# A change to a kernel

A Trainium2 kernel in raw Bass. Each change is traced through the code before it is run; then its result is given, and at the end why.

## The inputs

From the reference program:

~~~python
D_MODEL = 1024
BATCH = 1
SEQ = 1024
DEPTH = 1
PLE_DIM = 256
EPS = 1e-6
GLA_HEADS = 4
GLA_DK = 64
GLA_DV = 128
GLA_RANK = 16
GLA_TAU = 16.0
GLA_CHUNK = 64
GLA_WIDTH = GLA_HEADS * GLA_DV
NSA_HEADS = 8
NSA_KV_HEADS = 2
NSA_GROUP = NSA_HEADS // NSA_KV_HEADS
NSA_DH = 64
NSA_WIDTH = NSA_HEADS * NSA_DH
NSA_KVW = NSA_KV_HEADS * NSA_DH
CMP_LEN = 32
CMP_STRIDE = 16
CMP_HIDDEN = 2 * NSA_DH
SLC_BLOCK = 64
SLC_TOPN = 16
WINDOW = 512
Q_BLOCK = 128
N_BRANCH = 3
ROPE_THETA = 500000.0
ROPE_DIM = NSA_DH // 4
MIX_WIDTH = GLA_WIDTH + NSA_WIDTH
SPLIT_SIZES = [
    GLA_HEADS * GLA_DK,
    GLA_HEADS * GLA_DK,
    GLA_WIDTH,
    GLA_RANK,
    GLA_WIDTH,
    NSA_WIDTH,
    NSA_KVW, NSA_KVW,
    NSA_KVW, NSA_KVW,
    NSA_KVW, NSA_KVW,
    NSA_HEADS * N_BRANCH,
    NSA_WIDTH,
]
IN_WIDTH = int(sum(SPLIT_SIZES))
SPLIT_POINTS = [int(v) for v in np.cumsum(SPLIT_SIZES)[:-1]]
kernel_name = "hymba_gla_nsa_sandwich_ple"
_drawn_inputs = setup_inputs
def setup_inputs(seed: int = 0) -> dict:
    key = jax.random.key(seed)
    ks = jax.random.split(key, 24)
    f32 = jnp.float32
    def nrm(k, shape, scale):
        return jax.random.normal(k, shape, f32) * scale
    def gain(k, shape):
        return 1.0 + 0.01 * jax.random.normal(k, shape, f32)
    L = DEPTH
    return {
        "x": nrm(ks[0], (BATCH, SEQ, D_MODEL), 1.0),
        "p": nrm(ks[1], (DEPTH, BATCH, SEQ, PLE_DIM), 1.0),
        "pre_norm": gain(ks[2], (L, D_MODEL)),
        "w_in": nrm(ks[3], (L, D_MODEL, IN_WIDTH), D_MODEL ** -0.5),
        "gla_a_up": nrm(ks[4], (L, GLA_RANK, GLA_HEADS * GLA_DK), GLA_RANK ** -0.5),
        "gla_a_bias": nrm(ks[5], (L, GLA_HEADS * GLA_DK), 0.1),
        "gla_out_norm": gain(ks[6], (L, GLA_DV)),
        "cmp_pos_k": nrm(ks[7], (L, CMP_LEN, NSA_DH), 0.02),
        "cmp_w1_k": nrm(ks[8], (L, CMP_LEN * NSA_DH, CMP_HIDDEN), (CMP_LEN * NSA_DH) ** -0.5),
        "cmp_w2_k": nrm(ks[9], (L, CMP_HIDDEN, NSA_DH), CMP_HIDDEN ** -0.5),
        "cmp_pos_v": nrm(ks[10], (L, CMP_LEN, NSA_DH), 0.02),
        "cmp_w1_v": nrm(ks[11], (L, CMP_LEN * NSA_DH, CMP_HIDDEN), (CMP_LEN * NSA_DH) ** -0.5),
        "cmp_w2_v": nrm(ks[12], (L, CMP_HIDDEN, NSA_DH), CMP_HIDDEN ** -0.5),
        "w_out": nrm(ks[13], (L, MIX_WIDTH, D_MODEL), MIX_WIDTH ** -0.5),
        "post_norm": gain(ks[14], (L, D_MODEL)),
        "ple_proj": nrm(ks[15], (L, PLE_DIM, D_MODEL), PLE_DIM ** -0.5),
        "ple_gate": nrm(ks[16], (L, D_MODEL, D_MODEL), D_MODEL ** -0.5),
        "ple_norm": gain(ks[17], (L, D_MODEL)),
    }
def setup_inputs(seed=0):
    import zlib
    import numpy as np
    out = dict(_drawn_inputs(seed))
    spreads = {}
    factors = {'pre_norm': 4.432,
     'gla_out_norm': 46.924,
     'cmp_pos_k': 90.107,
     'cmp_pos_v': 157.159,
     'post_norm': 124.55,
     'ple_norm': 200.0,
     'gla_a_bias': 2.776}
    for name, (base, spread) in spreads.items():
        noise = np.random.default_rng([zlib.crc32(name.encode()), seed]).standard_normal(out[name].shape)
        drawn = base * np.exp(spread * noise) if base else spread * noise
        out[name] = __import__('jax').numpy.asarray(drawn.astype(out[name].dtype))
    for name, factor in factors.items():
        out[name] = (out[name] * factor).astype(out[name].dtype)
    return out
~~~

## The kernel

This version passes the check below. Parts that the changes do not touch are left out, as marked.

~~~python
from contextlib import ExitStack
import numpy as np
import concourse.bass as bass
from concourse import mybir
F32 = mybir.dt.float32
F32R = mybir.dt.float32r
BF16 = mybir.dt.bfloat16
U16 = mybir.dt.uint16
U32 = mybir.dt.uint32
ALU = mybir.AluOpType
ACT = mybir.ActivationFunctionType
FREE = mybir.AxisListType.X
P = 128
SEQ, DM = 1024, 1024
NT = SEQ // P
KD = DM // P
EPS = 1e-6
GH, GDK, GDV, RANK = 4, 64, 128, 16
# ... lines 19 to 28 left out
GQ, GV_, GA, GZ_ = 0, 512, 1024, 1040
NQ_, NKC, NKS, NG_, NZ_ = 1552, 2064, 2320, 2832, 2856
# ... lines 31 to 34 left out
LOADS = ((0, 1), (1, 4), (4, 8))
# ... lines 36 to 41 left out
def shape_constants():
# ... lines 43 to 69 left out
    for n, z in enumerate(LEVELS):
# ... lines 71 to 79 left out
def build_program(nc, a):
    chunks = chunk_plan()
    cidx = {c[0]: i for i, c in enumerate(chunks)}
# ... lines 83 to 88 left out
    def region(kb):
        at = used[0]
        used[0] += int(kb * 1024)
        return at
    def sb(name, shape, dt, at):
        return nc.alloc_sbuf_tensor_at(name, shape, dt, offset=at)
# ... lines 95 to 102 left out
    XTh = sb("xT_hi", [P, KD, SEQ], F32R, R1)
    XTl = sb("xT_lo", [P, KD, SEQ], F32R, R1 + 32768)
# ... lines 105 to 117 left out
    AGR = sb("rank_w_raw", [P, KD, 304], F32, R7)
# ... lines 119 to 134 left out
    def sm(name, shape, dt=F32, size=4):
        n = size
        for s in shape[1:]:
            n *= s
        at = small[0]
        small[0] += (n + 31) // 32 * 32
        assert small[0] <= R8 + int(7.9 * 1024)
        return sb(name, shape, dt, at)
    CT = sm("consts", [P, C_END])
    gpre = sm("pre_gain", [P, KD])
# ... lines 145 to 154 left out
    SU = sm("exp_sum", [P, 4 * 48])
# ... lines 156 to 172 left out
    XB = [sb(f"gla_x{i}", [P, 2, SEQ], F32, at) for i, at in enumerate((R7, R7 + 8192, R6))]
# ... lines 174 to 215 left out
    PSUM = ctx.enter_context(nc.psum_tensor("psum", [P, 8, 512], F32))
# ... lines 217 to 228 left out
    s_ag = [sem(f"rank_w_in{i}") for i in range(len(LOADS))]
# ... lines 230 to 244 left out
    s_xhi = sem("xT_hi_made")
    s_xlo = sem("xT_lo_made")
# ... lines 247 to 374 left out
    def place(c, b):
        col, t = divmod(b, 4)
        return t + 4 * (chunks[c][0][2] == "B"), slice(512 * col, 512 * col + 512)
    used_count = []
    for c, k in piece:
        used_count.append((used_count[-1] if used_count else 0) + (c > 0 and k < final_piece(c)))
    def wait_used(eng, i):
        c, k = piece[i]
        if k < final_piece(c):
            eng.wait_ge(s_wused, used_count[i])
        elif k == chunks[c][2] - 1:
            eng.wait_ge(s_bank, bank0[c + 1])
        else:
            eng.wait_ge(s_bank, bank0[c] + 4)
    def normed(t):
        return TMP[:, t]
    def w_hi(i):
        if i < KD:
            return AGW[:, i, RHI:]
        if 0 <= i - piece0[cidx["woA"]] < 2:
            return WEh[i - piece0[cidx["woA"]]][:]
        late = i - (len(piece) - 2)
        return Wh[:, i % SPLIT] if late < 0 else WX[:, late, 0]
    def w_lo(i):
        if 0 <= i - piece0[cidx["woA"]] < 2:
            return WEl[i - piece0[cidx["woA"]]][:]
        late = i - (len(piece) - 2)
        return Wl[:, i % SPLIT] if late < 0 else WX[:, late, 1]
    def w_in(i):
        if 0 <= i - piece0[cidx["woA"]] < 2:
            return WE[i - piece0[cidx["woA"]]][:]
        return AGR[:, i] if i < KD else raw[:, i % RAW]
    def wait_loaded(eng, i):
        if i < KD:
            eng.wait_ge(s_ag[[lo <= i < hi for lo, hi in LOADS].index(True)], 48)
        else:
            eng.wait_ge(s_raw[i % RAW], 16 * ((i - KD) // RAW + 1))
    def turned_parts(u):
# ... lines 413 to 418 stand in the diff
    def gla_out(t, h):
        at = t % 2 * 256 + h // 2 * P
        return bank(t // 2 * 2 + h % 2)[:, at:at + P]
    def gla_out_tile(t):
        both = PSUM[:, t // 2 * 2:t // 2 * 2 + 2, t % 2 * 256:t % 2 * 256 + 256]
        return both.rearrange("p r (c v) -> p c r v", v=P)
    def gla_out_read(b):
        return b // 2 * 2 + 2
    def level_rows(lev):
        return P - LEVELS[lev] // 2 if LEVELS[lev] >= 32 else P
    def level_bank(lev, half, par):
        return 4 * (lev % 3 == 1 or lev == 6) + 2 * half + par
    qorder = ((3, 2, 4, 1, 5, 0, 6, 7), (7, 6, 0, 5, 1, 4, 2, 3))
    EARLY = 2
    TRING = 3
    steps = [(kv, qt, br) for kv in range(NKV) for qt in qorder[kv] for br in range(3)]
    def head_column(g):
        return (g % 2 * 2 + g // 2) * P
    def span(qt, br):
        if br == 0:
            return 0, NCMP
        n = qt + 1 if br == 1 else min(qt + 1, WT)
        return (qt + 1 - n) * P, n * P
    units = []
    first_unit = []
    for s, (kv, qt, br) in enumerate(steps):
        first_unit.append(len(units))
        units += [(s, i) for i in range(-(-span(qt, br)[1] // P))]
    first_unit.append(len(units))
    events, event_of = [], {}
    for s_, (kv_, qt_, br_) in enumerate(steps):
        for g_ in range(GRP if br_ else 1):
# ... lines 451 to 460 left out
    for e_, (s_, g_) in enumerate(events):
# ... lines 462 to 502 left out
    def attention_timeline():
        ops, after = {}, {}
# ... lines 505 to 533 left out
        for u, (kind, _, half) in enumerate(stacks):
# ... lines 535 to 557 left out
        for s, step in enumerate(steps):
# ... lines 559 to 584 left out
        for u, (s, i) in enumerate(units):
            j = s // 3
            few = steps[s][2] == 0
            if not few:
                ops["scale", u] = "G", 1038, s
                after["scale", u] = [("gates", s)]
            ops["turn", u] = "P", 380 if few else 600, s
            after["turn", u] = [("cscale", s) if few else ("scale", u), ("low", u - TRING), ("stack_lo", soon - 1)] + [("gate_z", 0)] * (u == 2)
# ... lines 593 to 632 left out
        kinds = ["z_turn", "z_hi", "z_lo", "wo_load", "wo_hi", "wo_lo", "wo_mm", "gla_rms", "gla_gate", "values", "half", "output", "gated", "low", "high", "turn", "gate", "gates", "cmax", "cexp", "csub", "cmask", "clow", "cscale", "scale",
# ... lines 634 to 637 left out
        hand = {"PV": 37, "PA": 36, "VP": 145, "AP": 145, "GP": 170, "AV": 32, "VA": 35, "VG": 80, "AG": 80, "GV": 60, "GA": 60, "GS": 60, "VS": 60, "PS": 60}
        after = {op: [d for d in after[op] if d in ops] for op in ops}
# ... lines 640 to 651 left out
        def lay(backwards, rank, weight):
# ... lines 653 to 658 left out
            while heads:
                best = None
                for kind, op in heads.items():
# ... lines 662 to 664 left out
                    at = max(free.get(eng, 0) - overlap.get(eng, 0), ready[op])
                    key = at + weight * rank[op], at
                    if best is None or key < best[0]:
                        best = key, kind
                (_, at), kind = best
                op = heads.pop(kind)
                eng = ops[op][0]
                free[eng] = end[op] = at + ops[op][1]
                line.append(op)
                for d in frees[op]:
                    pair = ops[d][0] + eng if backwards else eng + ops[d][0]
                    ready[d] = max(ready[d], end[op] + hand.get(pair, 0))
                    missing[d] -= 1
                if queue[kind]:
                    heads[kind] = kind, queue[kind].pop()
            return max(end.values()), end, line
        chance = np.random.default_rng(SEED)
        best = last = lay(False, {op: -rest[op] for op in ops}, 0.002)
        for _ in range(ROUNDS):
            scatter, weights = (0, 500, 1500, 4000)[chance.integers(4)], (0.01, 0.02, 0.05, 0.5)
            seen = last[1] if chance.random() < 0.5 else best[1]
            noise = dict(zip(ops, chance.normal(0, 1, len(ops)) * scatter))
            whole, back, _ = lay(True, {op: noise[op] - seen[op] for op in ops}, weights[chance.integers(4)])
            found = lay(False, {op: whole - back[op] for op in ops}, weights[chance.integers(4)])
            if found[0] < 1.003 * last[0]:
                last = found
            best = min(best, found, key=lambda x: x[0])
        line = best[2]
        return line
    timeline = attention_timeline()
    def probs(s):
        kv, qt, br = steps[s]
        if br == 2 and s // 3 < EARLY:
            return PSL[:, (s // 3) % 2, :, 512:1024]
        return (PCM, PSL, PWN)[br][:, (s // 3) % 2]
    block = ctx.enter_context(nc.Block())
    @block.sync
    def _(sp):
        sp.dma_start(CT[:], a["consts"]).then_inc(s_const, 16)
# ... lines 704 to 715 stand in the diff
            if i >= KD + RAW:
                sp.wait_ge(s_wlo, i - RAW + 1)
            dst, s_in = w_in(i), s_raw[i % RAW]
            if name in wide:
                k, half = divmod(k, 2)
            rows = slice(k * P, (k + 1) * P)
            w = a["w_in"][0]
            if name[:2] in ("wo", "pg", "pp"):
                w = {"wo": a["w_out"], "pg": a["ple_gate"], "pp": a["ple_proj"]}[name[:2]][0]
                col = 512 * half
            else:
                col = {"gqk": GQ, "gv": GV_, "kv3": NKS, "nq": NQ_, "gz": GZ_, "nzA": NZ_, "nzB": NZ_}[name]
            sp.dma_start(dst, w[rows, col:col + 512]).then_inc(s_in, 16)
        def even_keys(pair, half):
            cols = slice(half * 512, half * 512 + 512)
            sp.wait_ge(s_qlo, stacks.index(("k", pair, half)) + 1)
            for r in (slice(0, 64), slice(64, 128)):
                sp.dma_start(KT[r, 2 * pair, :, cols].bitcast(F32),
                             KT[0:64, 2 * pair + 1, :, cols].bitcast(F32)).then_inc(s_kcopy[pair][half], 16)
        def odd_keys(pair, half):
            cols = slice(half * 512, half * 512 + 512)
            sp.wait_ge(s_kcopy[pair][half], 32)
            sp.dma_start(KT[0:64, 2 * pair + 1, :, cols].bitcast(F32),
# ... lines 739 to 746 stand in the diff
        for row in (32, RHI + 32):
            sp.dma_start(GAU[row:row + RANK, :], a["gla_a_up"][0]).then_inc(s_gau, 16)
        sp.dma_start(GBI[:], a["gla_a_bias"][0].rearrange("(c p) -> p c", p=P),
                     allow_slow_non_contiguous=True).then_inc(s_gau, 16)
        for i in range(KD, KD + RAW):
            load_piece(i)
        sp.wait_ge(s_wlo, KD)
        for n, (w1, w2, pe) in enumerate((("cmp_w1_k", "cmp_w2_k", "cmp_pos_k"),
                                          ("cmp_w1_v", "cmp_w2_v", "cmp_pos_v"))):
            for l in range(16):
                sp.dma_start(W1[:, n, l], a[w1][0, l * P:(l + 1) * P, :]).then_inc(s_small, 16)
            sp.dma_start(W2[:, n], a[w2][0]).then_inc(s_small, 16)
            sp.dma_start(PB[:, n], a[pe][0].rearrange("(l a) d -> (a d) l", a=2),
                         allow_slow_non_contiguous=True).then_inc(s_small, 16)
        sp.dma_start(GGN[:], a["gla_out_norm"][0].partition_broadcast(P)).then_inc(s_small, 16)
        for i in range(KD + RAW, piece0[cidx["nzB"]] + RAW):
            load_piece(i)
            if i == piece0[cidx["gqk"]] + 6:
                sp.wait_ge(s_rt, 2)
                sp.dma_start(rrow, RT[0:1, :]).then_inc(s_rst, 16)
            if i == piece0[cidx["nzA"]] + 5:
                sp.wait_ge(s_o, NT)
                sp.wait_ge(s_rst, 16)
                sp.dma_start(RTZ[:], rrow[0].partition_broadcast(P)).then_inc(s_rtz, 16)
            if i == piece0[cidx["gv"]] + 4:
                sp.wait_ge(s_la, 4)
                sp.wait_ge(s_gtr, 1)
                sp.dma_start(GM[:], a["gla_masks"].rearrange("p (l j) -> p l j", j=P)).then_inc(s_gm, 16)
        for kind, n in timeline:
            if kind == "load":
                load_piece(piece0[cidx["nzB"]] + n)
            elif kind == "wo_load":
# ... lines 779 to 785 left out
            elif kind == "odd_keys":
                odd_keys(n % 2, n // 2)
        for i in range(piece0[cidx["woA"]] + 2, len(piece)):
            if i < piece0[cidx["woA"]] + 2 + RAW:
                sp.wait_ge(s_pv, max(u for u in range(len(units)) if u % 4 == i % RAW) + 1)
            load_piece(i)
            n = i - piece0[cidx["woA"]] - RAW
            if n == 1:
                sp.wait_ge(s_pv, len(units))
                sp.dma_start(PR[:], a["p"][0, 0].rearrange("(t p) d -> p t d", p=P)).then_inc(s_pin, 16)
            if 0 < n <= NT:
                sp.dma_start(H[:, n - 1], a["x"][0, (n - 1) * P:n * P, :]).then_inc(s_h, 16)
            elif n == NT + 1:
                sp.dma_start(GPO[:], a["post_norm"][0].partition_broadcast(P)).then_inc(s_gn, 16)
                sp.dma_start(GPL[:], a["ple_norm"][0].partition_broadcast(P)).then_inc(s_gn, 16)
        for t in (4, 5):
            sp.wait_ge(s_hh, t + 1)
            sp.dma_start(a["out"][0, t * P:(t + 1) * P, :], H[:, t]).then_inc(s_oh, 16)
        for t in range(4):
            sp.wait_ge(s_eo, t + 1)
            sp.dma_start(a["out"][0, t * P:(t + 1) * P, :], H[:, t]).then_inc(s_out, 16)
        for n in range(4):
            t, cols = NT - 2 + n // 2, slice(n % 2 * 512, n % 2 * 512 + 512)
            sp.wait_ge(s_tf, n + 1)
            sp.dma_start(a["out"][0, t * P:(t + 1) * P, cols], H[:, t, cols]).then_inc(s_out, 16)
        sp.wait_ge(s_out, 16 * 8)
        sp.wait_ge(s_oh, 16 * 2)
        sp.wait_ge(s_acc, 16 * 2)
    @block.tensor
    def _(pe):
        pe.wait_ge(s_wu, 1)
        for _ in range(2):
            pe.matmul(bank(0)[:, 0:256], WU[:, 0:P], WU[:], start=True, stop=True)
# ... lines 819 to 825 stand in the diff
                    mm = pe.transpose(out[:, (t - lo) * P:(t - lo + 1) * P], XN[:, t, k * P:(k + 1) * P], ident)
            mm.then_inc(s_xtr, 1)
# ... lines 828 to 834 stand in the diff
            first, last = k == 0, k == KD - 1
            small = AGW[:, k, 0:RROWS]
            pe.matmul(out(0, RROWS), small, xh, start=first, stop=False)
            mm = pe.matmul(out(0, RROWS), small, xl, start=False, stop=last)
            if group and last:
                mm.then_inc(s_bank, 1)
            for m in (1, 2):
                wh = AGW[:, k, RROWS + P * (m - 1):RROWS + P * m]
                wl = AGL[:, k, P * (m - 1):P * m]
                pe.matmul(out(m, P), wh, xh, start=first, stop=False)
                pe.matmul(out(m, P), wh, xl, start=False, stop=False)
                mm = pe.matmul(out(m, P), wl, xh, start=False, stop=last)
                if group and last:
                    mm.then_inc(s_bank, 1)
        def rank_up(half, ct):
            pe.matmul(bank(2 * half + ct), GAU[0:RROWS, ct * P:(ct + 1) * P],
                      AG[0:RROWS, half * 512:half * 512 + 512],
                      start=True, stop=True).then_inc(s_la, 1)
        def keep_busy(n):
            for _ in range(n):
                pe.matmul(bank(0)[:, 0:256], ident, CT[:, 0:256], start=True, stop=True)
        pe.transpose(bank(1)[:, 0:KD], GPR[:], ident[0:KD, 0:KD]).then_inc(s_gptr, 1)
        keep_busy(3)
        for t in range(2):
            pe.wait_ge(s_x[t], 16)
            for u in range(4):
                for k, _, _, out in turned_parts(u):
                    mm = pe.transpose(out[:, t * P:(t + 1) * P], XN[:, t, k * P:(k + 1) * P], ident)
                if t:
                    mm.then_inc(s_xtr, 1)
        keep_busy(3)
        pe.wait_ge(s_padz, 1)
        for k in range(KD):
# ... lines 868 to 887 left out
        def project(name, tokens, ready=None, begin=0, first_order=None, between={}):
# ... lines 889 to 891 left out
            for k in range(kt):
# ... lines 893 to 895 left out
                kk, col = divmod(k, 2) if name in wide else (k, 0)
                first, final = kk == 0, k >= final_piece(c)
                xh, xl = tokens(kk)
                for b in range(4 * col, 4 * col + 4) if name in wide else range(banks):
# ... lines 900 to 905 left out
                    if moving:
                        lo, hi = cuts[b if name in gate_bank else b // 2]
                        ts = slice(0, 512) if name in gate_bank else slice(b % 2 * 512, b % 2 * 512 + 512)
                        ops = ((wh[:, lo:hi], xh[:, ts]), (wh[:, lo:hi], xl[:, ts]), (wl[:, lo:hi], xh[:, ts]))
                        out = bank(gate_bank[name][b] if name in gate_bank else b)[0:hi - lo, :]
# ... lines 911 to 915 left out
                    for n, (lhs, rhs) in enumerate(ops):
# ... lines 917 to 923 left out
        def xt(k):
            return XTh[:, k], XTl[:, k]
# ... lines 926 to 937 left out
        def diagonal(t):
# ... lines 939 to 941 left out
            for ct in range(2):
                at = t * GH + 2 * ct
                mm = pe.matmul(bank(7)[:, at:at + 64], QKP[:, ct, t * P:(t + 1) * P],
# ... lines 945 to 996 left out
        def decay_level(lev, chunk):
# ... lines 998 to 1000 left out
            for half in range(2):
# ... lines 1002 to 1006 left out
                for i in range(4):
                    t = 4 * half + i
                    for ct in range(2):
                        for par in range(2):
                            r, at = slice(64 * par, 64 * par + 64), (2 * i + ct) * 64
# ... lines 1012 to 1014 left out
                            mm = pe.matmul(bank(level_bank(lev, half, par))[0:m, at:at + 64], own[:, 0:m], later,
# ... lines 1016 to 1070 left out
        def gate_piece(k):
# ... lines 1072 to 1075 left out
            for b in range(4):
                at = gate_bank["nzB"][b]
                if k == 0 and at in gate_bank["nzA"]:
                    wait_read(pe, cidx["nzA"], gate_bank["nzA"].index(at))
                elif k == 0:
                    pe.wait_ge(s_oge, gla_out_read(at))
                out, cols = bank(at), slice(b * P, (b + 1) * P)
                pe.matmul(out, wh[:, cols], XTh[:, k, 512:1024], start=(k == 0), stop=False)
                pe.matmul(out, wh[:, cols], XTl[:, k, 512:1024], start=False, stop=False)
                mm = pe.matmul(out, wl[:, cols], XTh[:, k, 512:1024], start=False, stop=False)
            mm.then_inc(s_wused, 1)
        def gate_end(b):
            c = cidx["nzB"]
            out, cols = bank(gate_bank["nzB"][b]), slice(b * P, (b + 1) * P)
            for k in range(WHOLE, KD):
# ... lines 1091 to 1094 left out
                pe.matmul(out, wh[:, cols], XTh[:, k, 512:1024], start=False, stop=False)
                pe.matmul(out, wh[:, cols], XTl[:, k, 512:1024], start=False, stop=False)
                mm = pe.matmul(out, wl[:, cols], XTh[:, k, 512:1024], start=False, stop=(k == KD - 1))
# ... lines 1098 to 1161 left out
        def turn(u):
# ... lines 1163 to 1176 left out
            else:
                for g in range(GRP):
                    at = head_column(g)
                    mm = pe.transpose(out[:, at:at + P], probs(s)[:, g, i * P:i * P + P], ident)
# ... lines 1181 to 1230 left out
        def mixed(group):
            def tokens(k):
                if k < 4:
                    pe.wait_ge(s_mlo, 4 * group + k + 1)
# ... lines 1235 to 1252 left out
        def turn_h(group):
            pe.wait_ge(s_hh, 4 * group + 4)
            for k in range(KD):
                wait_read(pe, cidx["pgA" if group else "woB"], k)
                for i in range(4):
                    mm = pe.transpose(bank(k)[:, i * P:(i + 1) * P],
                                      H[:, 4 * group + i, k * P:(k + 1) * P], ident)
                mm.then_inc(s_htr, 1)
        def turned_h(group):
            def tokens(k):
                pe.wait_ge(s_hlo, KD * group + k + 1)
                return HTh[:, k], HTl[:, k]
            return tokens
        def turned_p(k):
            return pTh[:, k], pTl[:, k]
        turn_h(0)
        project("pgA", turned_h(0), lambda b: pe.wait_ge(s_hlo, b + 1))
        turn_h(1)
        project("ppA", turned_p, lambda b: pe.wait_ge(s_hlo, KD + b + 1))
        project("pgB", turned_h(1))
        c = cidx["ppB"]
        for t in range(4):
            for half, kk in ((0, 0), (0, 1), (1, 0), (1, 1)):
                i, b = piece0[c] + 2 * kk + half, 4 * half + t
                if kk == 0:
                    wait_read(pe, cidx["pgB"], b)
                pe.wait_ge(s_wlo, i + 1)
                ts = slice((4 + t) * P, (5 + t) * P)
                pe.matmul(bank(b), pTh[:, kk, ts], w_hi(i), start=(kk == 0), stop=False)
                pe.matmul(bank(b), pTh[:, kk, ts], w_lo(i), start=False, stop=False)
                mm = pe.matmul(bank(b), pTl[:, kk, ts], w_hi(i), start=False, stop=(kk == 1))
                if kk == 1:
                    mm.then_inc(s_bank, 1)
    @block.scalar
    def _(act):
        chain = [0]
        def link(ins):
# ... lines 1290 to 1295 stand in the diff
        act.activation(gpre[:], bank(1)[:, 0:KD], ACT.Copy).then_inc(s_gpre, 1)
        act.wait_ge(s_gpre, 1)
        def split_hi(i):
            c, k = piece[i]
            w = chunks[c][4]
            wait_loaded(act, i)
            if i >= KD + SPLIT and i < len(piece) - 2 and not 0 <= i - piece0[cidx["woA"]] < 2:
                own = 0 <= i - SPLIT - piece0[cidx["woA"]] < 2
                wait_used(act, i - SPLIT - 2 * own)
            act.activation(w_hi(i)[:, 0:w], w_in(i)[:, 0:w], ACT.Copy).then_inc(s_whi, 1)
# ... lines 1306 to 1313 stand in the diff
        for u in range(4):
            split_hi(u)
            take_hi(u)
        for u in range(4, KD):
            split_hi(u)
        for u in range(4, KD):
            take_hi(u)
        sum_squares(0)
        sum_squares(2)
        for u in range(KD, 2 * KD):
            take_hi(u)
        sum_squares(4)
        sum_squares(6)
        for k in range(SPLIT):
            split_hi(KD + k)
        for half in range(2):
            act.wait_ge(s_rrow, half + 1)
            act.activation(RT[:, half * 512:half * 512 + 512], bank(6 + half), ACT.Copy).then_inc(s_rt, 1)
        def read_out(c, banks=None):
            name = chunks[c][0]
            for b in banks or range(chunks[c][3]):
                ps, done = bank(b), bank0[c] + b + 1
                mine = reader(c, b) == "A"
                out = None
                if name in plain and mine:
                    act.wait_ge(s_bank, done)
                    scale = st[:, 2, b:b + 1] if name in ("gv", "nq") else 1.0
                    if name == "gv":
                        out = GV[:, b]
                    elif name == "nq":
                        act.wait_ge(s_kdec, 1)
                        out = NQ[:, b].rearrange("p h d -> p (h d)")
                    else:
                        t, cols = place(c, b)
                        out = MIX[:, t, cols]
                    act.activation(out, ps, ACT.Copy, scale=scale).then_inc(s_eva, 1)
                elif name == "kv3":
                    act.wait_ge(s_bank, done)
                    v = ps.rearrange("p (r w c) -> p r w c", r=2, w=2)
                    act.activation(KSW[:, b].rearrange("p (r c) d -> p r (c d)", r=2), v[:, :, 0], ACT.Copy,
                                   scale=st[:, 2, b:b + 1])
                    act.activation(VS[:, b, :, :, 0:DH], v[:, :, 1].rearrange("p r (c d) -> p r c d", c=2),
                                   ACT.Copy, scale=st[:, 2, b:b + 1]).then_inc(s_vhi, 1)
                elif name == "gz":
# ... lines 1358 to 1362 left out
                    act.activation(SG[:, b % 2], ps, ACT.Sigmoid, scale=st[:, 2, b:b + 1]).then_inc(s_sig, 1)
                elif name == "nzA":
                    gate_sigmoid(0, b)
                elif name in ("pgA", "pgB"):
                    act.wait_ge(s_bank, done)
                    t, cols = place(c, b)
                    act.activation(GATE[:, t, cols], ps, ACT.Sigmoid).then_inc(s_eva, 1)
# ... lines 1370 to 1377 left out
        def softplus(n):
# ... lines 1379 to 1383 left out
            if n == 1:
                act.activation(GLS[:], GLS[:], ACT.Exp, scale=-1.0).then_inc(s_soft, 1)
            else:
                act.activation(GLS[:], GLS[:], ACT.Ln, bias=1.0).then_inc(s_sp, 1)
        def decay_exponents(lev):
            z, x = LEVELS[lev], XB[lev % 3]
            act.wait_ge(s_dec_d, lev + 1)
            act.activation(halves(x, z, True), halves(x, z, True), ACT.Exp, scale=-1.0 / 16)
            act.activation(halves(x, z, False), halves(x, z, False), ACT.Exp, scale=1.0 / 16).then_inc(s_dec_e, 1)
        def decays_from_start():
            act.wait_ge(s_lv, 10)
            act.activation(XB[1][:], GB[:], ACT.Exp, scale=1.0 / 16).then_inc(s_dec_t, 1)
            act.activation(GBL[:], GB[:].rearrange("p c (t j) -> p c t j", j=P)[:, :, :, P - 1], ACT.Exp,
                           scale=1.0 / 16)
        def decays_to_end():
            act.wait_ge(s_ddk, 1)
            act.activation(XB[2][:], XB[2][:], ACT.Exp, scale=1.0 / 16).then_inc(s_dec_t, 1)
        def keys_to_tokens():
            act.wait_ge(s_qdec, 1)
            for w in range(4):
                act.wait_ge(s_kt, w + 1)
                act.activation(KTN[:, 2 * w:2 * w + 2].rearrange("p t c -> p (t c)"), bank(w),
                               ACT.Copy).then_inc(s_ktn, 1)
        def gla_outputs():
            for t in range(NT):
                act.wait_ge(s_o, t // 2 * 2 + 2)
                act.activation(GV[:, t].rearrange("p (c r v) -> p c r v", c=2, r=2), gla_out_tile(t),
                               ACT.Copy).then_inc(s_oge, 1)
# ... lines 1412 to 1430 left out
        act.activation(CB[:], bank(7)[:, 0:2], ACT.Copy).then_inc(s_cbr, 1)
# ... lines 1432 to 1442 left out
        for par in range(2):
            r = slice(64 * par, 64 * par + NCMP)
            ins = act.activation(VC[r, :, par, 0:DH], bank(5)[r, 0:P].rearrange("p (c d) -> p c d", c=2), ACT.Copy)
# ... lines 1446 to 1462 left out
        def stack_hi(u):
            kind, h, half = stacks[u]
            act.wait_ge(s_qtr, u + 1)
            cols, ps = slice(half * 512, half * 512 + 512), bank(stack_bank[u])
            if kind == "q":
                for par in range(2):
                    ins = act.activation(QS[0:64, 2 * h + par, cols], ps[64 * par:64 * par + 64], ACT.Copy)
            elif kind == "k":
                ins = act.activation(k_hi(2 * h + 1)[:, cols], ps, ACT.Copy)
            else:
                ins = act.activation(KC1[:, :, 0:NCMP], ps[:, 0:P].rearrange("p (c j) -> p c j", c=2)[:, :, 0:NCMP],
                                     ACT.Copy)
            ins.then_inc(s_qhi, 1)
        def exponent(n):
# ... lines 1477 to 1480 left out
            act.activation(probs(s)[:, g, 0:nk], probs(s)[:, g, 0:nk], ACT.Exp, bias=NM[:, n:n + 1],
                           scale=-1.0, accum_out=SU[:, n:n + 1]).then_inc(s_exp, 1)
        def compressed_low(s):
# ... lines 1484 to 1490 left out
            act.activation(probs(s)[:, :, 0:NCMP], low, ACT.Copy).then_inc(s_clow, 1)
        def compressed_exponent(s):
            act.wait_ge(s_csub, compressed_count(s))
            x = probs(s)[:, :, 0:NCMP]
            act.activation(x, x, ACT.Exp, scale=-1.0).then_inc(s_cexp, 1)
        def tile_hi(u):
# ... lines 1497 to 1505 left out
            act.activation(PTh[:, u % 4, 0:w], bank(4 + u % TRING)[:, 0:w], ACT.Copy).then_inc(s_phi, 1)
        def output_half(j):
# ... lines 1508 to 1510 left out
            act.activation(OB[:], bank(7)[64:128], ACT.Copy).then_inc(s_ob, 1)
        def z_hi(u):
            act.wait_ge(s_mtr, u + 1)
            act.activation(MGh[:, u % 4, u // 4 * 512:u // 4 * 512 + 512], bank(u % 4), ACT.Copy).then_inc(s_mhi, 1)
# ... lines 1515 to 1545 left out
        def turn_p():
            for u in range(4):
                act.wait_ge(s_ptr, u + 1)
                act.activation(pTh[:, u // 2, u % 2 * 512:u % 2 * 512 + 512], bank(4 + u),
                               ACT.Copy).then_inc(s_pphi, 1)
        def mix_squares(group):
            wait_chunk_read(act, cidx["wo" + "AB"[group]])
            for t in range(4 * group, 4 * group + 4):
                squares(MIX, t, st, s_hss)
        def turn_h(group):
            for k in range(KD):
                act.wait_ge(s_htr, KD * group + k + 1)
                act.activation(HTh[:, k, 512 * group:512 * group + 512], bank(k), ACT.Copy).then_inc(s_hhi, 1)
# ... lines 1559 to 1562 left out
        def split_nsa():
            act.wait_ge(s_nend, 2 * NT)
            for m in range(4):
                if m == 2:
                    wait_used(act, piece0[cidx["woA"]] + 1)
                act.activation(MNh[:, m], NZ[:, m], ACT.Copy).then_inc(s_nhi, 1)
# ... lines 1569 to 1575 left out
        for t in range(4):
            for half in range(2):
# ... lines 1578 to 1581 left out
                act.activation(SQ[:, t % 2, cols], GATE[:, 4 + t, cols], ACT.Square, scale=DM ** -0.5,
                               accum_out=st2[:, half, 4 + t:5 + t]).then_inc(s_tss, 1)
    @block.gpsimd
    def _(pool):
# ... lines 1586 to 1593 left out
        def x_rms(group):
            ts = slice(4 * group, 4 * group + 4)
# ... lines 1596 to 1598 left out
        def split_lo(i):
# ... lines 1600 to 1602 left out
            if i < KD:
                pool.tensor_tensor(AGW[:, i, 0:48], AGR[:, i, 0:48], AGW[:, i, RHI:RROWS].bitcast(F32), ALU.subtract)
                pool.tensor_tensor(AGL[:, i], AGR[:, i, 48:304], AGW[:, i, RROWS:].bitcast(F32),
                                   ALU.subtract).then_inc(s_wlo, 1)
                return
            pool.tensor_tensor(w_lo(i)[:, 0:w], w_in(i)[:, 0:w],
                               w_hi(i)[:, 0:w].bitcast(F32), ALU.subtract).then_inc(s_wlo, 1)
# ... lines 1610 to 1647 left out
        def compressed_less_max(s):
            x = probs(s)[:, :, 0:NCMP]
            pool.wait_ge(s_csum, compressed_count(s))
            pool.tensor_tensor(x, x, NM[:, GRP * s:GRP * s + GRP].unsqueeze(2).to_broadcast([P, GRP, NCMP]),
                               ALU.subtract).then_inc(s_csub, 1)
# ... lines 1653 to 1675 left out
        for kind, n in timeline:
# ... lines 1677 to 1698 left out
            elif kind == "scale":
# ... lines 1700 to 1707 left out
                    inverse_rms(stats[:, 1, ts], stats[:, 2, ts], stats[:, 0, ts], DM, 4, done)
        def last_rms(t):
            ts = slice(4 + t, 5 + t)
            pool.wait_ge(s_tss, 2 * t + 2)
            pool.tensor_scalar(st2[:, 1, ts], st2[:, 0, ts], st2[:, 1, ts], EPS, ALU.add, ALU.add).then_inc(s_mean, 1)
            mean_count[0] += 1
            pool.wait_ge(s_mean, mean_count[0])
            pool.tensor_tensor(st2[:, 2, ts], st2[:, 1, ts], CT[:, C_HALF:C_HALF + 1], ALU.pow).then_inc(s_tr, 1)
        def add_last(t):
            pool.wait_ge(s_to, t + 1)
            pool.wait_ge(s_oh, 16 * 2)
            pool.dma_start(a["out"][0, (4 + t) * P:(5 + t) * P, :], normed(t)[:], accum_op=ALU.add).then_inc(s_acc, 16)
        last_rms(0)
        last_rms(1)
        add_last(0)
        last_rms(2)
        add_last(1)
        last_rms(3)
    @block.vector
    def _(dve):
        chain = [0]
        def link(ins):
            chain[0] += 1
            ins.then_inc(s_d, 1)
            dve.wait_ge(s_d, chain[0])
        dve.memset(WU[:], 0.0).then_inc(s_wu, 1)
        dve.wait_ge(s_const, 32)
        def sum_squares(n):
            t = SUM_DVE[n]
            dve.wait_ge(s_x[t], 16)
            if n:
                dve.wait_ge(s_ssq_d, n)
# ... lines 1740 to 1751 stand in the diff
                              st[:, 2, 4 * half:4 * half + 4].unsqueeze(2).to_broadcast([P, 4, P]),
                              ALU.mult).then_inc(s_rdg, 1)
        dve.memset(AGW[:, :, 48:RHI].bitcast(F32), 0.0)
        dve.memset(GAU[:], 0.0).then_inc(s_padz, 1)
        dve.memset(VC[:].rearrange("p c r d -> p (c r d)").bitcast(F32), 0.0).then_inc(s_vcz, 1)
        for u in range(KD):
            take_lo(u)
        sum_squares(0)
        sum_squares(1)
        for u in range(KD, 2 * KD):
            take_lo(u)
        sum_squares(2)
        sum_squares(3)
        rms_diagonal(0)
        rms_diagonal(1)
        def read_out(c, banks=None):
            name = chunks[c][0]
            for b in banks or range(chunks[c][3]):
                ps, done = bank(b), bank0[c] + b + 1
                mine = reader(c, b) == "D"
                if not mine:
                    continue
                if name in plain:
                    dve.wait_ge(s_bank, done)
                    if name in ("gv", "nq"):
                        out = GV[:, b] if name == "gv" else NQ[:, b].rearrange("p h d -> p (h d)")
                        dve.tensor_scalar(out, ps, st[:, 2, b:b + 1], None, ALU.mult).then_inc(s_evd, 1)
                        continue
                    t, cols = place(c, b)
                    dve.tensor_copy(MIX[:, t, cols], ps).then_inc(s_evd, 1)
                elif name == "gqk":
                    dve.wait_ge(s_bank, done)
                    cols = slice(b % 2 * 512, b % 2 * 512 + 512)
                    dve.scalar_tensor_tensor(GQK[:, b // 2, cols], ps, GDK ** -0.5 if b < 4 else 1.0, RT[:, cols],
                                             ALU.mult, ALU.mult).then_inc(s_evd, 1)
                elif name == "kv3":
                    dve.wait_ge(s_vhi, b + 1)
                    v = ps.rearrange("p (r w c) -> p r w c", r=2, w=2)[:, :, 1]
                    for r in range(2):
                        ins = dve.scalar_tensor_tensor(VS[:, b, r, :, DH:P], v[:, r].rearrange("p (c d) -> p c d", c=2),
                                                       st[:, 2, b:b + 1], VS[:, b, r, :, 0:DH].bitcast(F32),
                                                       ALU.mult, ALU.subtract)
                    ins.then_inc(s_evd, 1)
                elif name == "ag":
# ... lines 1796 to 1799 left out
                    if m == 0:
                        dve.tensor_tensor(AG[0:RROWS, cols], ps[0:RROWS], RT[0:RROWS, cols],
                                          ALU.mult).then_inc(s_evd, 1)
                        continue
                    for kv in range(NKV):
                        r, blocks = slice(64 * kv, 64 * kv + 64), slice(half * 32, half * 32 + 32)
                        token = [x.rearrange("p (i e a) -> p a e i", e=CSTR // 2, a=2) for x in (ps[r], RT[r, cols])]
# ... lines 1807 to 1810 left out
                elif name == "gz":
                    dve.wait_ge(s_sig, b + 1)
                    dve.scalar_tensor_tensor(GZ[:, b], ps, st[:, 2, b:b + 1], SG[:, b % 2],
                                             ALU.mult, ALU.mult).then_inc(s_evd, 1)
                elif name in ("ppA", "ppB"):
# ... lines 1816 to 1818 left out
                    dve.tensor_tensor(g, ps, g, ALU.mult).then_inc(s_evd, 1)
        def rotate(x, cos, sin, n, tmp):
# ... lines 1821 to 1823 left out
            def like(t):
                size = 1
                for d in sh[1:]:
                    size *= d
                t = t[:, 0:size]
# ... lines 1829 to 1835 left out
            dve.tensor_tensor(x1, x1, t2, ALU.subtract)
# ... lines 1837 to 1847 left out
        def level_diff(lev):
# ... lines 1849 to 1852 left out
            dve.tensor_tensor(x[:].rearrange("p c (n z) -> p (c n) z", z=z), b2,
                              b2[:, :, z // 2 - 1:z // 2].to_broadcast([P, 2 * SEQ // z, z]),
                              ALU.subtract).then_inc(s_dec_d, 1)
# ... lines 1856 to 1902 left out
        for par in range(2):
            r = slice(64 * par, 64 * par + NCMP)
            ins = dve.tensor_tensor(VC[r, :, par, DH:P], bank(5)[r, 0:P].rearrange("p (c d) -> p c d", c=2),
                                    VC[r, :, par, 0:DH].bitcast(F32), ALU.subtract)
# ... lines 1907 to 1910 left out
        link(dve.scalar_tensor_tensor(GLZ[:], GLZ[:], 0.0, GLS[:], ALU.min, ALU.subtract))
# ... lines 1912 to 1943 left out
        dve.tensor_tensor(XB[2][:].rearrange("p c (t j) -> p (c t) j", j=P),
                          b3[:, :, P - 1:P].to_broadcast([P, 2 * NT, P]), b3, ALU.subtract).then_inc(s_ddk, 1)
# ... lines 1946 to 1993 left out
        def stack_lo(u):
            kind, h, half = stacks[u]
            dve.wait_ge(s_qhi, u + 1)
            cols, ps = slice(half * 512, half * 512 + 512), bank(stack_bank[u])
            if kind == "q":
                for par in range(2):
                    ins = dve.tensor_tensor(QS[64:128, 2 * h + par, cols], ps[64 * par:64 * par + 64],
                                            QS[0:64, 2 * h + par, cols].bitcast(F32), ALU.subtract)
            elif kind == "k":
                ins = dve.tensor_tensor(k_lo(2 * h + 1)[:, cols], ps, k_hi(2 * h + 1)[:, cols].bitcast(F32), ALU.subtract)
            else:
                for kc in (KC1, KC2):
                    dve.memset(kc[:, :, NCMP:NCMP + 1].bitcast(F32), 0.0)
                ins = dve.tensor_tensor(KC2[:, :, 0:NCMP],
                                        ps[:, 0:P].rearrange("p (c j) -> p c j", c=2)[:, :, 0:NCMP],
                                        KC1[:, :, 0:NCMP].bitcast(F32), ALU.subtract)
# ... lines 2010 to 2052 left out
        def tile_lo(u):
# ... lines 2054 to 2058 left out
            dve.tensor_tensor(PTl[:, u % 4, 0:w], bank(4 + u % TRING)[:, 0:w], PTh[:, u % 4, 0:w].bitcast(F32),
                              ALU.subtract).then_inc(s_plo, 1)
# ... lines 2061 to 2074 left out
        def z_lo(u):
            cols = slice(u // 4 * 512, u // 4 * 512 + 512)
            dve.wait_ge(s_mhi, u + 1)
            dve.tensor_tensor(MGl[:, u % 4, cols], bank(u % 4), MGh[:, u % 4, cols].bitcast(F32),
                              ALU.subtract).then_inc(s_mlo, 1)
# ... lines 2080 to 2096 left out
        for m in range(4):
            dve.wait_ge(s_nhi, m + 1)
            dve.tensor_tensor(MNl[:, m], NZ[:, m], MNh[:, m].bitcast(F32), ALU.subtract).then_inc(s_nlo, 1)
# ... lines 2100 to 2103 left out
        def make_h(group):
            dve.wait_ge(s_hr, group + 1)
            for t in range(4 * group, 4 * group + 4):
                add_normed(MIX, t, st, GPO, s_hh)
        def turn_h(group):
            for k in range(KD):
                cols = slice(group * 512, group * 512 + 512)
                dve.wait_ge(s_hhi, KD * group + k + 1)
                dve.tensor_tensor(HTl[:, k, cols], bank(k), HTh[:, k, cols].bitcast(F32),
                                  ALU.subtract).then_inc(s_hlo, 1)
        read_out(cidx["woA"])
        for u in range(4):
            cols = slice(u % 2 * 512, u % 2 * 512 + 512)
            dve.wait_ge(s_pphi, u + 1)
            dve.tensor_tensor(pTl[:, u // 2, cols], bank(4 + u), pTh[:, u // 2, cols].bitcast(F32),
                              ALU.subtract).then_inc(s_pplo, 1)
# ... lines 2120 to 2158 left out
_INS = ["x", "p", "pre_norm", "w_in", "gla_a_up", "gla_a_bias", "gla_out_norm", "cmp_pos_k", "cmp_w1_k",
# ... lines 2160 to 2177 left out
~~~

## The check

Each version is built for the chip and then run in the instruction-level simulator with its race detector on. The run must end, and the outputs must be finite and agree with the reference within bounds. A version can fail by a data race, a semaphore race, a deadlock, NaN or inf, wrong values, a read of memory that it has not written, or a refusal by the build. The simulator fills memory that was never written with NaN and refuses most reads of bytes that still belong to an earlier tile.

## Change 1, to the kernel above

~~~diff
--- before.py
+++ after.py
@@ -413,6 +413,8 @@
         lo, hi = GROUPS[min(u // 4, 2)]
         ks = [2 * (u % 4), 2 * (u % 4) + 1] if u < KD else [u - KD]
         return [(k, lo, hi, bank(3 + u % 5)[:, n * 256:n * 256 + (hi - lo) * P]) for n, k in enumerate(ks)]
+    def parts_done(u):
+        return 2 * min(u + 1, KD) + max(u + 1 - KD, 0)
     def halves(ap, z, first):
         v = ap.rearrange("p c (n z) -> p (c n) z", z=z)
         return v[:, :, 0:z // 2] if first else v[:, :, z // 2:z]
@@ -704,12 +706,6 @@
         sp.dma_start(GPR[:], a["pre_norm"][0].rearrange("(k p) -> k p", p=P)).then_inc(s_const, 16)
         def load_x(t):
             sp.dma_start(XN[:, t], a["x"][0, t * P:(t + 1) * P, :]).then_inc(s_x[t], 16)
-        def load_rank_pieces(n):
-            lo, hi = LOADS[n]
-            rows, w = slice(lo * P, hi * P), a["w_in"][0]
-            for at, col, size in ((0, NG_, 32), (32, GA, RANK), (48, NKC, 256)):
-                sp.dma_start(AGR[:, lo:hi, at:at + size],
-                             w[rows, col:col + size].rearrange("(k p) c -> p k c", p=P)).then_inc(s_ag[n], 16)
         def load_piece(i):
             c, k = piece[i]
             name = chunks[c][0]
@@ -739,8 +735,6 @@
                          KT[64:128, 2 * pair + 1, :, cols].bitcast(F32)).then_inc(s_kcopy[pair][half], 16)
         load_x(0)
         load_x(1)
-        for n in range(len(LOADS)):
-            load_rank_pieces(n)
         for t in range(2, NT):
             load_x(t)
         sp.wait_ge(s_padz, 1)
@@ -819,7 +813,7 @@
         pe.wait_ge(s_const, 32)
         def turn_x(u):
             if u >= 5:
-                pe.wait_ge(s_xlo, u - 4)
+                pe.wait_ge(s_xlo, parts_done(u - 5))
             for k, lo, hi, out in turned_parts(u):
                 for t in range(lo, hi):
                     pe.wait_ge(s_x[t], 16)
@@ -828,7 +822,7 @@
         def project_rank(group, k):
             lo, hi = GROUPS[group]
             pe.wait_ge(s_wlo, k + 1)
-            pe.wait_ge(s_xlo, 4 * group + k // 2 + 1 if group < 2 else 2 * KD)
+            pe.wait_ge(s_xlo, KD * group + k + 1 if group < 2 else parts_done(2 * KD - 1))
             xh, xl = XTh[:, k, lo * P:hi * P], XTl[:, k, lo * P:hi * P]
             def out(m, rows):
                 return bank(3 * (group == 2) + m)[0:rows, lo % 4 * P:lo % 4 * P + (hi - lo) * P]
@@ -1290,6 +1284,14 @@
             chain[0] += 1
             ins.then_inc(s_a, 1)
             act.wait_ge(s_a, chain[0])
+        def load_rank_pieces(n):
+            lo, hi = LOADS[n]
+            rows, w = slice(lo * P, hi * P), a["w_in"][0]
+            for at, col, size in ((0, NG_, 32), (32, GA, RANK), (48, NKC, 256)):
+                act.dma_start(AGR[:, lo:hi, at:at + size],
+                             w[rows, col:col + size].rearrange("(k p) c -> p k c", p=P)).then_inc(s_ag[n], 16)
+        for n in range(len(LOADS)):
+            load_rank_pieces(n)
         act.wait_ge(s_const, 32)
         act.activation(first_table[:], CT[:, C_ONE:C_ONE + 2], ACT.Copy)
         act.wait_ge(s_gptr, 1)
@@ -1306,8 +1308,7 @@
         def take_hi(u):
             act.wait_ge(s_xtr, u + 1)
             for k, lo, hi, ps in turned_parts(u):
-                ins = act.activation(XTh[:, k, lo * P:hi * P], ps, ACT.Copy, scale=gpre[:, k:k + 1])
-            ins.then_inc(s_xhi, 1)
+                act.activation(XTh[:, k, lo * P:hi * P], ps, ACT.Copy, scale=gpre[:, k:k + 1]).then_inc(s_xhi, 1)
         def sum_squares(t):
             act.wait_ge(s_x[t], 16)
             link(act.activation(DUMP[:, 0], XN[:, t], ACT.Square, accum_out=st[:, 0, t:t + 1]))
@@ -1740,12 +1741,11 @@
             dve.tensor_tensor_reduce(DUMP[:, 1], XN[:, t], XN[:, t], 1.0, 0.0,
                                      ALU.mult, ALU.add, st[:, 0, t:t + 1]).then_inc(s_ssq_d, 1)
         def take_lo(u):
-            dve.wait_ge(s_xhi, u + 1)
-            for k, lo, hi, ps in turned_parts(u):
+            for n, (k, lo, hi, ps) in enumerate(turned_parts(u)):
                 cols = slice(lo * P, hi * P)
-                ins = dve.scalar_tensor_tensor(XTl[:, k, cols], ps, gpre[:, k:k + 1], XTh[:, k, cols].bitcast(F32),
-                                               ALU.mult, ALU.subtract)
-            ins.then_inc(s_xlo, 1)
+                dve.wait_ge(s_xhi, parts_done(u - 1) + n + 1)
+                dve.scalar_tensor_tensor(XTl[:, k, cols], ps, gpre[:, k:k + 1], XTh[:, k, cols].bitcast(F32),
+                                         ALU.mult, ALU.subtract).then_inc(s_xlo, 1)
         def rms_diagonal(half):
             dve.wait_ge(s_rms, half + 1)
             dve.tensor_tensor(DR[:, half], ident.unsqueeze(1).to_broadcast([P, 4, P]),
~~~

### Trace

1. Hunks in order.
 - `parts_done(u)` is new and returns a count; it touches no memory.
 - On the sync queue, `load_rank_pieces` and its three calls go (`AGR`, `s_ag`).
 - `turn_x` waits `s_xlo` at `parts_done(u - 5)` (banks 3 to 7).
 - `project_rank` waits `s_xlo` at `KD * group + k + 1`, or `parts_done(2 * KD - 1)` for group 2.
 - On the scalar queue, `load_rank_pieces` reappears as `act.dma_start`, ahead of `act.wait_ge(s_const, 32)`.
 - `take_hi` increments `s_xhi` per part instead of per unit.
 - `take_lo` waits and increments per part (`s_xhi`, `s_xlo`).

2. The counts. `turned_parts(u)` gives two parts for u below `KD` = 8 and one from 8 to 15. By hand, `parts_done(-1)` = 2·0 + max(-8, 0) = 0, `parts_done(0)` = 2, `parts_done(3)` = 8, `parts_done(7)` = 16, `parts_done(8)` = 17, `parts_done(15)` = 24. `take_hi` runs u = 0..3, 4..7, 8..15 in order, so `s_xhi` ends at 8·2 + 8 = 24. `take_lo` runs 0..7, then 8..15, so `s_xlo` also ends at 24. Both are incremented by one engine, whose queue the Trainium skill's PSUM page calls strict FIFO.

3. `take_lo` waits. For u = 0 they are 1 and 2; for u = 4, `parts_done(3) + 1` = 9 and 10; for u = 8, `parts_done(7) + 1` = 17; for u = 15, 24. Each wait names the very activation that wrote `XTh[:, k, cols]`, which the DVE then subtracts. The SBUF data dependency is therefore complete.

4. `turn_x` reuse of banks. Unit u reuses `bank(3 + u % 5)` from u - 5. For u = 5 the wait is `parts_done(0)` = 2: both DVE parts of unit 0 are done. For u = 12 it is `parts_done(7)` = 16, all of unit 7. For u = 15 it is `parts_done(10)` = 19, unit 10. The scalar reads finish before the matching DVE reads by the `s_xhi` waits. Unit 4 uses bank 7 with no wait, and units 0 to 3 use banks 3 to 6, so nothing earlier lies there. No PE write overtakes a reader.

5. `project_rank`. Group 0, k = 0 waits 1, when part k = 0 exists; k = 1 waits 2; k = 7 waits 8. Group 1, k = 0 waits 9, the first part of unit 4; k = 7 waits 16. Group 2 waits 24, all parts, and writes banks 3 to 5 only after every reader of those banks has finished. Do other waits on `s_xlo` or `s_xhi` keep old values? None is printed; lines 868 to 887 are left out. A stale threshold on the PE after group 2 would be covered by the 24 already waited for. The diagonal products in banks 6 and 7 feed on `DR`, which the DVE makes after all of its `take_lo` calls in its own order.

6. The moved loads. Each `s_ag[n]` still gets three increments of 16, and `wait_loaded` asks for 48, the full total. The DMA page puts DMAs from ACT on the hardware path, with no cast and no transpose here, so the operands are legal. The three column ranges 0:32, 32:48 and 48:304 fill all 304 columns of `AGR` for `lo:hi` over 0..8, so nothing stays unwritten. The DMAs are issued before any scalar wait, so no cycle forms: `split_hi(0)` waits on loads already issued earlier on that same queue. `AGR` had no earlier writer in the printed code, and its removed sync position carried no wait with it. The sync queue's later `sp.wait_ge(s_padz, 1)` is unaffected.

7. Deadlock through the finer waits? The PE asks for `s_xlo` values no later than before; the DVE asks for `s_xhi` values no later than before; the scalar engine still waits `s_xtr` at u + 1 once per unit. Every new threshold is reached at or before the point where its old one was reached. No new cycle.

8. PSUM bank sharing between the scalar engine and the DVE. Both parts of a unit below 8 lie in one bank: `bank(3 + u % 5)[:, n * 256:...]`. For u = 0 that is bank 3, columns 0:256 and 256:512 (less if the group is narrower), all 128 partitions. Before the change, `ins.then_inc(s_xhi, 1)` fired after the second activation only, so the DVE touched bank 3 when the scalar engine was finished with it. Does any line still hold that?

9. Following it: the scalar engine finishes part 0 of unit 0 and raises `s_xhi` to 1, then goes straight on to part 1, a read of bank 3, with no wait between. The DVE, released by `dve.wait_ge(s_xhi, 1)`, starts `scalar_tensor_tensor` with `ps` in bank 3. Nothing orders these two reads: the scalar engine waits on nothing of the DVE's, and the DVE's wait for 2 comes only before its second part. They use different columns, but the same bank and all four quadrants.

10. Is a read against a read harmless? The Trainium skill's PSUM page says that two different engines on one bank and quadrant collide, "reads against reads included", that disjoint columns do not help, and that colliding readers mostly get wrong data. An activation of about 256 elements lasts hundreds of nanoseconds, so the overlap is likely in every unit 0 to 7 where the DVE is idle at release. Units 8 to 15 hold one part per bank, and there the DVE starts after the only scalar read.

11. Does the rest of the kernel treat a bank this way? `kv3` increments `s_vhi` only on the second scalar read of a bank, and the DVE waits for it. `gla_outputs` waits `s_o` at `t // 2 * 2 + 2`, for both tiles of a bank pair, before it reads either. In both, a bank is handed over whole, in line with the page's rule to guard by bank. The change breaks that for banks 3 to 7.

12. Weighing. Counts, loads, coverage and reuse all close. The one fault is the unordered pair of PSUM reads in units 0 to 7, first met at unit 0 in bank 3. It is a bank conflict with no ordering edge, and it is met before any output is compared. The remaining doubt is whether two reads of disjoint columns are reported at all; if not, the values come out right. The forecast is a failure as a PSUM bank conflict.

Verdict before the run: it fails with a data race (chance of passing: 35 in 100).

### Result

The version failed with a data race.

~~~text
PsumBankConflict: PSUM bank conflict (core 0): DVE READ(psum) and the earlier Activation READ(psum) both use PSUM bank 3, partitions 0-31, and nothing orders them: the earlier instruction is Activation instruction #14 and engine DVE is only synchronized with Activation instructions through #13.
Prior Instruction I-5942 : ACT Activation out=[dt.float32r@xT_hi_49_set+1024:[[8192, 128], [1, 256]]] in=[dt.float32@psum_set+1792:[[4096, 128], [1, 256]], 0, dt.float32@pre_gain_81_set+1:[[8, 128], [1, 1]], 0] func=ActivationFunctionType.Copy  update:S[xT_hi_made]++1
Current Instruction I-8490 : DVE TensorScalarPtr wait:S[xT_hi_made]>=1 out=[dt.float32r@xT_lo_50_set:[[8192, 128], [1, 256]]] in=[dt.float32@psum_set+1536:[[4096, 128], [1, 256]], dt.float32@pre_gain_81_set:[[8, 128], [1, 1]], dt.float32@xT_hi_49_set:[[8192, 128], [1, 256]]] op0=AluOpType.mult reverse0=False op1=AluOpType.subtract reverse1=False apply_transpose=False is_tensor_scalar_addr=False is_scalar_tensor_tensor=True is_tensor_tensor_scan=False negate_second_output=False  update:S[xT_lo_made]++1
~~~

## Trying a fix

Step 9 found it: Activation #14 reads `psum_set+1792`, part 1 of unit 0, while the DVE, ordered only through #13 by `wait:S[xT_hi_made]>=1`, reads `+1536`; both lie in bank 3. A repair must make the DVE wait for the unit's last scalar read.

~~~diff
--- before.py
+++ after.py
@@ -1742,7 +1742,7 @@
                                      ALU.mult, ALU.add, st[:, 0, t:t + 1]).then_inc(s_ssq_d, 1)
         def take_lo(u):
-            for n, (k, lo, hi, ps) in enumerate(turned_parts(u)):
+            dve.wait_ge(s_xhi, parts_done(u))
+            for k, lo, hi, ps in turned_parts(u):
                 cols = slice(lo * P, hi * P)
-                dve.wait_ge(s_xhi, parts_done(u - 1) + n + 1)
                 dve.scalar_tensor_tensor(XTl[:, k, cols], ps, gpre[:, k:k + 1], XTh[:, k, cols].bitcast(F32),
                                          ALU.mult, ALU.subtract).then_inc(s_xlo, 1)
~~~

`parts_done(u)` is 2 for unit 0, 16 for unit 7 and 24 for unit 15, so every DVE read follows all scalar reads of its bank. `s_xlo` still rises once per part, so the PE thresholds keep their meaning, and the scalar engine never waits for the DVE inside a unit. The remaining risk is an old threshold in a left-out line, or a hidden ordering fault around the moved `AGR` loads; both look unlikely. Chance of passing: 90 in 100.

The patched version passed the check.

The pass confirms that one wait at `parts_done(u)` closes the bank conflict; the patched version was not run on a chip. It is a cure: the second scalar read is now ordered before the DVE enters the bank. It gives up the overlap of scalar part 1 with DVE part 0 and keeps the moved loads and per-part `s_xlo`. The try's "A repair must make the DVE wait" is too strong: placing the two parts in different banks would also separate the reads. Its "every DVE read follows all scalar reads of its bank" holds only within one unit: unit 5 is read from bank 3 after unit 0, and there the `s_xlo` wait in `turn_x` keeps the units apart.

## Why change 1 failed

The rule comes from the Trainium skill's PSUM page, and the check enforces it: two engines may not use one bank and quadrant at once, reads against reads and disjoint columns included.

Before the change, `take_hi` raised `s_xhi` only after the last part of a unit, and `take_lo` waited for that count before its first read.

A chip would be harmed if the reads overlap: the page measured ScalarE-read with VectorE-read on one bank and quadrant raising the error on every execute, with colliding readers mostly getting wrong data. This kernel was not run on a chip.

The trace in hindsight. Step 9 decided it, and step 10 supplied the rule; both hold.

Recounted: `parts_done(3)` = 8, `parts_done(10)` = 16 + 3 = 19, `parts_done(15)` = 24.

The result settles step 12's doubt whether "two reads of disjoint columns are reported at all": they are. The patched version keeps the loads on the scalar queue and the per-part thresholds on `s_xlo`, so the closings of steps 5 and 6 hold in the simulator.

Step 5 rested partly on left-out lines: the matmuls into banks 6 and 7 that use `DR` are not printed.

To carry over. When a semaphore increment is moved from the last to each of several accesses of one PSUM bank, check whether the released engine enters that bank, in the same 32-partition quadrant, while the first engine still uses it; disjoint columns and read-only access do not excuse it.
